# A change to a kernel

A Trainium2 kernel in raw Bass. Each change is traced through the code before it is run; then its result is given, and at the end why.

## The inputs

From the reference program:

~~~python
D_MODEL = 2048
BATCH = 1
SEQ = 256
DEPTH = 2
EXPAND = 2
D_INNER = EXPAND * D_MODEL
CONV_K = 4
EPS = 1e-6
LRU_WIDTH = D_INNER // 2
LRU_BLOCKS = 16
LRU_BLOCK = LRU_WIDTH // LRU_BLOCKS
LRU_C = 8.0
MLSTM_WIDTH = D_INNER - LRU_WIDTH
MLSTM_HEADS = 4
MLSTM_DV = MLSTM_WIDTH // MLSTM_HEADS
MLSTM_DQK = MLSTM_DV // 2
MLSTM_CHUNK = 64
MLSTM_GATE_IN = MLSTM_HEADS * (2 * MLSTM_DQK + MLSTM_DV)
EVEN_IN = LRU_WIDTH + MLSTM_WIDTH + D_INNER
SSD_HEADDIM = 64
SSD_HEADS = D_INNER // SSD_HEADDIM
SSD_GROUPS = 8
SSD_HPG = SSD_HEADS // SSD_GROUPS
SSD_STATE = 128
SSD_CHUNK = 128
SSD_CONV_DIM = D_INNER + 2 * SSD_GROUPS * SSD_STATE
SSD_IN = D_INNER + SSD_CONV_DIM + SSD_HEADS
N_EVEN = (DEPTH + 1) // 2
N_ODD = DEPTH // 2
HEAD_DIM = 128
ATTN_WIDTH = D_MODEL // 2
N_Q_HEADS = ATTN_WIDTH // HEAD_DIM
N_KV_HEADS = max(1, N_Q_HEADS // 4)
GQA_GROUP = N_Q_HEADS // N_KV_HEADS
KV_WIDTH = N_KV_HEADS * HEAD_DIM
WINDOW = 128
BLOCK = 128
GMLP_HEAD_DIM = 128
CHUNK = 128
def setup_inputs(seed=0):
    out = dict(first_inputs(seed))
    for name, value in second_inputs(seed + 1).items():
        if name != "x":
            out[name + "_2"] = value
    return out
def setup_inputs(seed=0):
    import zlib
    import numpy as np
    out = dict(_drawn_inputs(seed))
    spreads = {}
    factors = {'e_lru_ba': 8.0,
     'e_lru_bx': 8.0,
     'e_conv_m_b': 6.547,
     'e_m_norm': 3.795,
     'norm1_g_2': 3.575,
     'q_norm_g_2': 8.0,
     'k_norm_g_2': 8.0,
     'sink_2': 8.0,
     'sgu_ln_g_2': 8.0,
     'sgu_ln_b_2': 8.0,
     'b_s_2': 7.673,
     'attn_out_g_2': 5.511,
     'sgu_out_g_2': 6.337,
     'norm2_g_2': 5.491,
     'conv_b_2': 8.0}
    for name, (base, spread) in spreads.items():
        noise = np.random.default_rng([zlib.crc32(name.encode()), seed]).standard_normal(out[name].shape)
        drawn = base * np.exp(spread * noise) if base else spread * noise
        out[name] = __import__('jax').numpy.asarray(drawn.astype(out[name].dtype))
    for name, factor in factors.items():
        out[name] = (out[name] * factor).astype(out[name].dtype)
    return out
~~~

## The kernel

This version passes the check below. Parts that the changes do not touch are left out, as marked.

~~~python
import numpy as np
import concourse.bass as bass
from concourse import mybir
from concourse.alu_op_type import AluOpType as ALU
F32 = mybir.dt.float32
F32R = mybir.dt.float32r
ACT = mybir.ActivationFunctionType
AX = mybir.AxisListType.X
MUL, ADD, SUB, MAX, MIN = ALU.mult, ALU.add, ALU.subtract, ALU.max, ALU.min
P = 128
T = 256
D = 2048
# ... lines 13 to 22 left out
PARAMS = {
    "pa": [("e_norm", 16), ("cl_w", 64), ("cl_b", 16), ("cm_w", 64), ("cm_b", 16), ("lam", 16), ("ba", 16),
           ("bx", 16), ("mnorm", 16), ("o_norm", 16), ("bif", 2), ("wif", 256)],
    "pb": [("cw", 192), ("cb", 48), ("dtb", 1), ("alog", 1), ("dskip", 32), ("gnorm", 32), ("fnorm", 16),
# ... lines 27 to 31 left out
    at, o = {}, 0
    for name, n in PARAMS[kind]:
        at[name] = o
# ... lines 35 to 41 left out
    def wait_ge(self, sem, value):
        if value > self.known.get(sem, 0):
            self.e.wait_ge(sem, value)
            self.known[sem] = value
class Count:
    def __init__(self, sem):
        self.sem = sem
        self.n = 0
    def up(self, ins):
        ins.then_inc(self.sem, 1)
        self.n += 1
class Schedule:
    def __init__(self):
# ... lines 55 to 58 left out
        self.events = {}
# ... lines 60 to 75 left out
    def close(self):
# ... lines 77 to 82 left out
        for c, (src, col, blocks) in enumerate(self.chunks):
            half = (len(blocks) + 1) // 2
            for part in (0, 1):
# ... lines 86 to 88 left out
                for j, k in mine:
                    if k == len(self.jobs[j][2]) - 1:
                        kind, i, _ = self.jobs[j]
# ... lines 92 to 100 left out
    def at(self, kind, b):
        return self.ends.get((kind, b), ())
    def end_of(self, kind, i):
        return self.end[self.index[(kind, i)]]
    def done(self, kind, i):
        return self.job_done[self.index[(kind, i)]]
    def event(self, name, i, b):
        self.ends.setdefault((name, b), []).append(i)
        self.events[(name, i)] = b
# ... lines 110 to 130 left out
        self.ap, self.sem, self.turn, self.out, self.bank = ap, sem, turn, turn + 1, bank
        self.done = None
def schedule(I):
    S = Schedule()
# ... lines 135 to 149 left out
    xm = [("xm", x, I["w_e_in"][16 + x], h_(0)) for x in range(16)]
    S.group(*xm[:3])
    S.group(xm[3])
    for h in range(1, 4):
        for x in range(4):
            S.group(xm[h * 4 + x])
# ... lines 156 to 160 left out
    for n in range(16):
        S.group(("zl", n, I["w_e_in"][32 + n], h_(0)))
        S.group(("lru", n, I["w_e_in"][n], h_(0)))
    out("res", 0, lambda n: I["w_e_out"][n], y_(0, [*range(16, 32), *range(16)]))
    S.group(("dt", 0, I["w_o_in"][80], h_(1)))
    for g in range(8):
        S.group(("sB", g, I["w_o_in"][64 + g], h_(1)))
        S.group(("sC", g, I["w_o_in"][72 + g], h_(1)))
        for i in range(4):
            S.group(("sx", g * 4 + i, I["w_o_in"][32 + g * 4 + i], h_(1)))
        for i in range(4):
            S.group(("sz", g * 4 + i, I["w_o_in"][g * 4 + i], h_(1)))
    out("res", 1, lambda n: I["w_o_out"][n], y_(1, range(32)))
    for l in range(2):
        hl, w = h_(2 + 2 * l), lambda n: I["w_in2"][l * 28 + n]
        S.group(("K", l * 2, w(8), hl), ("K", l * 2 + 1, w(9), hl), ("V", l * 2, w(10), hl), ("V", l * 2 + 1, w(11), hl))
# ... lines 177 to 190 left out
            if half == 0:
                S.group(*js[:3])
                js = js[3:]
            for j in js:
                S.group(j)
            out("res", 3 + 3 * l + half, lambda n: I["w_down"][(l * 16 + n) * 2 + half],
                [("f", l, i) for i in range(22 * half, 22 * half + 22)])
# ... lines 198 to 213 stand in the diff
        S.event("attn", l, S.end_of("Q", l * 8 + 7) + 26)
        for i in range(8):
            S.event("sgt", l * 8 + i, s0 + 18 + i)
            S.event("sgm", l * 8 + i, max(S.end_of("gu", l * 8 + i) + (8 if i < 7 else 4), s0 + 22 + i))
    return S
def build(nc, I, out):
    S = schedule(I)
    NB = len(S.beats) + TAIL
    at, ends, ev = S.at, S.end_of, S.events
    sems = {}
    def sem(name):
        if name not in sems:
            sems[name] = nc.alloc_semaphore("s_" + name)
        return sems[name]
# ... lines 228 to 235 left out
    X_, _ = place("X", 16 * T)
    H_, _ = place("H", 32 * T, F32R)
# ... lines 238 to 244 left out
    IDN, _ = place("IDN", P)
    ONE, _ = place("ONE", P)
    CMK, _ = place("CMK", P)
    KC, _ = place("KC", 8)
    PAR = [place(f"PAR{i}", PARW)[0] for i in range(2)]
    RS_, _ = place("RS", T)
    SS_, _ = place("SS", T)
    SQ_, _ = place("SQ", T)
    RL_, _ = place("RL", T)
    halves, _ = place("halves", 64)
    gn5, _ = place("gn5", 64)
    small_, _ = place("small", 96)
    oA = (arena[0] + 63) // 64 * 64
    assert oA + 45 * KB <= nc.sbuf_usable_end, (oA, nc.sbuf_usable_end)
    X = [X_[:, i * T:(i + 1) * T] for i in range(16)]
# ... lines 260 to 265 left out
    rstd, ss, sq, rl = RS_[:, :], SS_[:, :], SQ_[:, :], RL_[:, :]
    def slots(name, n, kb, cols=T, dt=F32):
        return [place(f"{name}{i}", cols, dt, at=oA + (kb * KB if i == 0 else kb * KB + i * cols * 4))[0][:, :]
                for i in range(n)]
# ... lines 270 to 272 left out
    O_ = place("O_", 16 * T, at=oY + 16 * KB)[0]
    XS = [place(f"XS{i}", 16 * T, F32R, at=oY + (32 + 16 * i) * KB)[0] for i in range(2)]
    Vt = [V_[:, i * 512:(i + 1) * 512] for i in range(8)]
    Og = [O_[:, i * T:(i + 1) * T] for i in range(16)]
    Q = slots("Qs", 8, 0)
    K = slots("Ks", 8, 8)
    NMB = slots("NMB", 2, 16, 2 * T)
    xt = slots("xt", 2, 20)
    xm_s = slots("xms", 3, 23)
    xm_o = slots("xmo", 3, 26)
    v_s = slots("vs", 3, 29)
    E0, E1, em, dn = slots("E", 4, 32)
# ... lines 285 to 291 stand in the diff
    lr = slots("lr", 2, 7)
    li = slots("li", 2, 9)
    ll2 = slots("ll2", 2, 11)
    ls = slots("ls", 2, 13)
    lz = slots("lz", 3, 29) + slots("lz_", 1, 15)
    lt = slots("lt", 2, 20)
    ct = small_[:, 0:8]
# ... lines 299 to 308 left out
    sd_z = slots("sdz", 4, 32)
# ... lines 310 to 332 left out
    v2 = slots("v2", 2, 35)
# ... lines 334 to 350 left out
    for kind, i, _ in S.jobs:
# ... lines 352 to 356 left out
    last_in = [("lru", 15), ("sz", 31), ("gu", 7), ("fu", 43), ("gu", 15), ("fu", 87)]
    small = Banks(psM, [sem(f"bank{i}") for i in range(4)])
    qk_n = lambda kind, i: i // 2 * 10 + i % 2 if kind == "K" else i // 8 * 10 + 2 + i % 8
    NORM_LAYER = {0: 1, 2: 3, 4: 4, 5: 5}
    GAIN = {0: ("pa", "o_norm"), 2: ("pc0", "norm2"), 4: ("pc0", "nextn"), 5: ("pc1", "norm2")}
    py_done = {}
# ... lines 363 to 369 stand in the diff
            return dts
        if kind in ("K", "Q"):
            return qs[qk_n(kind, i) % 4]
        if kind in ("sB", "sC", "sx"):
            return sd_s[({"sB": 6 * i, "sC": 6 * i + 1, "sx": 6 * (i // 4) + 2 + i % 4}[kind]) % 3]
        if kind in ("gv", "gu"):
            return g_s[(i // 8 * 16 + (8 if kind == "gu" else 0) + i % 8) % 3]
        tiles, n = PLACE[kind]
        return tiles[i % n]
    def operand(key):
# ... lines 380 to 391 left out
        if a == 0:
            return (y, sem("yh_lo"), k - 15) if k >= 16 else (y, sem("yl_lo"), k + 1)
# ... lines 394 to 396 left out
    def pe(e):
# ... lines 398 to 400 left out
            ins.then_inc(sem("small"), 1)
# ... lines 402 to 456 left out
        def lstm(b):
# ... lines 458 to 470 left out
                gates_add(8 + i, K[i])
            for _ in at("gates", b - 2):
                use = take("gt")
                w.wait_ge(small["gate"].sem, small["gate"].out)
                for j in range(2):
                    for hf in range(2):
# ... lines 477 to 483 stand in the diff
                    ins = e.transpose(use.ap[:, hf * 4:hf * 4 + 4], ig[0:4, hf * P:(hf + 1) * P], IDN[0:4, 0:4])
                ready(use, ins)
            for h in at("head", b - 1):
                w.wait_ge(sem("ev"), evn[("k", h * 2 + 1)])
                for a in range(2):
                    use = take(("qk", h, a))
# ... lines 490 to 493 left out
            for h in at("head", b - 8):
# ... lines 495 to 498 left out
            for i in range(4):
                for h in at("head", b - 9 - i):
                    use = take(("pn", h, i))
                    last_v = small[("vt", h * 4 + 3)]
                    w.wait_ge(last_v.sem, last_v.out)
                    e.matmul(use.ap[:, 0:T], Vt[h * 2][:, i * P:(i + 1) * P], E0, start=True, stop=False)
# ... lines 505 to 513 stand in the diff
                e.matmul(use.ap[:, 0:T], LW[n % 4][:, 0:P], lxc[n % 3], start=True, stop=True)
                ready(use, e.matmul(use.ap[:, T:2 * T], LW[n % 4][:, P:2 * P], lxc[n % 3], start=True, stop=True))
        def norms(b):
            for r in at("res", b - 4):
                stage, n = divmod(r, 16)
                if n == 15 and stage in NORM_LAYER:
                    w.wait_ge(sem("ssq"), sum(1 for s in NORM_LAYER if s <= stage) * 16)
# ... lines 521 to 533 left out
        def ssd(b):
            for _ in at("dt", b - 8):
# ... lines 536 to 542 left out
            for g in at("cb", b):
                use = take(("cb", g))
# ... lines 545 to 567 left out
            for g in at("gnorm", b):
# ... lines 569 to 575 left out
        def attention(b):
# ... lines 577 to 588 left out
            for i in at("V", b - 3):
                use = take(("vv", i))
                w.wait_ge(sem("ev"), evn[("V", i)])
                for hf in range(2):
                    ins = e.transpose(use.ap[:, hf * P:(hf + 1) * P], v2[i % 2][:, hf * P:(hf + 1) * P], ident)
# ... lines 594 to 657 left out
    def act_prog(e):
        w = Waits(e)
        own = Count(sem("a_own"))
        copy = lambda o, i, scale=1.0: e.activation(o, i, ACT.Copy, scale=scale)
# ... lines 662 to 669 left out
        def root(use, o, scale, done):
            w.wait_ge(sem("small"), use.done)
# ... lines 672 to 676 left out
            e.activation(rl, use.ap[:, 0:T], ACT.Ln, bias=eps_c, scale=scale).then_inc(use.sem, 1)
            w.wait_ge(use.sem, use.out)
            e.activation(o, rl, ACT.Exp, scale=-0.5).then_inc(done, 1)
# ... lines 680 to 686 left out
        def halves_of(b):
            for x in at("xm", b):
# ... lines 689 to 691 left out
                half("xm", x)
            for y in at("v", b):
                if y >= 3:
                    w.wait_ge(sem("small"), small[("vt", y - 3)].done)
                half("v", y)
            for kind in ("o", "q", "k"):
                for i in at(kind, b):
                    half(kind, i)
            for n in at("z", b):
                if n >= 2:
                    for name in ("xm_conv0", "xm_conv1", "c_lo0", "c_lo1"):
# ... lines 703 to 709 stand in the diff
                w.wait_ge(sem("small"), small[("vt", 15)].done)
                if n >= 4:
                    w.wait_ge(sem("l_scan"), n - 3)
                half("zl", n)
            for n in at("lru", b):
                w.wait_ge(sem("small"), small[("qk", 3, 1)].done)
                if n >= 2:
                    w.wait_ge(sem("l_conv"), n - 1)
                half("lru", n)
            for _ in at("dt", b):
# ... lines 720 to 724 left out
            for g in at("sC", b):
                if g:
                    w.wait_ge(sem("x_conv0"), 2 * g)
                half("sC", g)
# ... lines 729 to 737 left out
            for n in at("sz", b):
                if n >= 4:
                    w.wait_ge(sem("s_y"), n - 3)
                half("sz", n)
# ... lines 742 to 745 left out
            for i in at("V", b):
                if i > 1:
                    w.wait_ge(sem("small"), small[("vv", i - 2)].done)
                half("V", i)
# ... lines 750 to 753 left out
                    w.wait_ge(sem("small"), small[("sc", i - 4, 1)].done)
# ... lines 755 to 769 left out
        def start():
# ... lines 771 to 781 left out
            own.up(e.activation(st2, st, ACT.Exp, scale=-1.0))
# ... lines 783 to 788 left out
        def lstm_in(b):
            for x in at("xm", b - 2):
                h, i = divmod(x, 4)
                w.wait_ge(sem("ev"), evn[("xm", x)])
                if h >= 2:
                    w.wait_ge(sem("big"), S.done("o", (h - 2) * 4 + 3))
                copy(operand(("m", h, i))[0][:, 0:T], xm_s[x % 3]).then_inc(sem("m_hi"), 1)
            for par_, off in ((0, 4), (1, 8)):
                for x in at("xm", b - off):
                    if x % 2 == par_:
                        w.wait_ge(sem(f"xm_conv{par_}"), x // 2 + 1)
                        w.wait_ge(sem(f"xm_act{par_}"), x // 2)
                        e.activation(xt[par_], xm_o[x % 3], ACT.Tanh, scale=0.5).then_inc(sem(f"xm_tanh{par_}"), 1)
                for x in at("xm", b - off - 2):
# ... lines 803 to 810 left out
                w.wait_ge(sem("small"), use.done)
# ... lines 812 to 814 left out
            for y in at("o", b - 2):
                w.wait_ge(sem("ev"), evn[("o", y)])
                e.activation(Og[y], Og[y], ACT.Tanh, scale=0.5).then_inc(sem("o_tanh"), 1)
        def gates(b):
            for _ in at("gates", b - 1):
                use = small["gate"]
                w.wait_ge(sem("small"), use.done)
                copy(gs[:, 0:16], use.ap[:, 0:16]).then_inc(use.sem, 1)
            for _ in at("gates", b - 3):
                use = small["gt"]
                w.wait_ge(sem("small"), use.done)
                e.activation(ig[0:4, :], use.ap[0:4, 0:T], ACT.Identity, bias=par("pa", "bif", 0, 1, 4))
                e.activation(gf[0:4, :], use.ap[0:4, T:2 * T], ACT.Identity,
                             bias=par("pa", "bif", 1, 1, 4)).then_inc(use.sem, 1)
                w.wait_ge(use.sem, use.out)
                own.up(e.activation(gz[0:4, :], gf[0:4, :], ACT.Abs))
                w.wait_ge(own.sem, own.n)
# ... lines 832 to 842 stand in the diff
        def heads(b):
            for h in at("head", b):
                w.wait_ge(sem("st_m0"), 16)
                w.wait_ge(sem("st_m1"), 16)
                if h >= 2:
                    w.wait_ge(sem("h_e"), h - 1)
# ... lines 849 to 851 left out
            for h in at("head", b - 4):
# ... lines 853 to 858 left out
            for h in at("head", b - 9):
                use = small[("pd", h)]
                w.wait_ge(sem("small"), use.done)
                if h >= 1:
                    w.wait_ge(small[("pn", h - 1, 3)].sem, small[("pn", h - 1, 3)].out)
                e.activation(dn, use.ap[:, 0:T], ACT.Abs).then_inc(use.sem, 1)
            for h in at("head", b - 22):
                w.wait_ge(sem("h_y"), 4 * h)
                root(small[("hc", h)], hr, 1.0 / 512, sem("h_rms"))
            for i in range(4):
                for h in at("head", b - 24 - i):
                    n = 4 * h + i
                    w.wait_ge(sem("h_y"), n + 1)
                    w.wait_ge(sem("big"), S.done("k", 7))
                    copy(YH[16 + n], hs[i], 0.25).then_inc(sem("yh_hi"), 1)
        def lru(b):
# ... lines 875 to 881 stand in the diff
                w.wait_ge(sem("z_act"), 16)
                e.activation(lt[n % 2], lz[n % 4], ACT.Tanh, scale=0.5).then_inc(sem("lz_tanh"), 1)
            for n in at("lru", b - 1):
                w.wait_ge(sem("small"), small[("qk", 3, 1)].done)
# ... lines 886 to 899 stand in the diff
                own.up(e.activation(r, r, ACT.Tanh))
                w.wait_ge(own.sem, own.n)
# ... lines 902 to 911 stand in the diff
                copy(YH[n], ll2[n % 2], 0.25).then_inc(sem("yl_hi"), 1)
        def norms(b):
            for r in at("res", b - 2):
                stage, n = divmod(r, 16)
                if stage in NORM_LAYER:
                    key, name = GAIN[stage]
# ... lines 918 to 932 left out
                            w.wait_ge(sem("small"), sum_done[("fin", n - 4)])
# ... lines 934 to 946 left out
        def ssd(b):
            q = slice(0, 64)
            for _ in at("dt", b - 2):
# ... lines 950 to 955 left out
                own.up(e.activation(dtv[q], dtv[q], ACT.Exp, scale=-1.0))
# ... lines 957 to 959 left out
            for _ in at("dt", b - 5):
                w.wait_ge(sem("dt_rows"), 1)
                e.dma_start(scr_c, dtz[q]).then_inc(sem("st_cs"), 16)
            for _ in at("dt", b - 9):
                use = small["dt"]
                w.wait_ge(sem("small"), use.done)
                copy(ncs, use.ap[:, 0:128], -1.0)
                copy(dtk, use.ap[:, 128:256], 0.5).then_inc(use.sem, 1)
            for kind, off, o in (("sB", 9, sd_b), ("sC", 11, sd_c)):
                for g in at(kind, b - off):
                    w.wait_ge(sem("bc_conv"), 2 * g + (kind == "sC") + 1)
                    w.wait_ge(sem("odd_act"), 4 * g + (kind == "sC"))
                    e.activation(sd_t[1], o, ACT.Tanh, scale=0.5).then_inc(sem("odd_tanh"), 1)
            for x in at("sx", b - 3):
                if x % 2 == 0:
                    w.wait_ge(sem("x_conv0"), x // 2 + 1)
                    w.wait_ge(sem("x_even"), x // 2)
                    e.activation(sd_t[0], sd_x[x % 8], ACT.Tanh, scale=0.5).then_inc(sem("x_tanh"), 1)
            for x in at("sx", b - 10):
                if x % 2 == 1:
                    w.wait_ge(sem("x_conv1"), x // 2 + 1)
                    w.wait_ge(sem("odd_act"), 4 * (x // 4) + 2 + x % 4 // 2)
                    e.activation(sd_t[1], sd_x[x % 8], ACT.Tanh, scale=0.5).then_inc(sem("odd_tanh"), 1)
            for n in at("sz", b - 2):
                w.wait_ge(sem("ev"), evn[("sz", n)])
                w.wait_ge(sem("sz_act"), n - 1) if n > 1 else None
                e.activation(sd_zt[n % 2], sd_z[n % 4], ACT.Tanh, scale=0.5).then_inc(sem("sz_tanh"), 1)
# ... lines 987 to 996 left out
                    w.wait_ge(sem("small"), use.done)
                    if g >= 2:
                        w.wait_ge(sem("small"), py_done[(g - 2) * 8 + 7])
# ... lines 1000 to 1003 left out
            for g in at("gsum", b):
# ... lines 1005 to 1008 left out
            for g in at("gnorm", b - 1):
                w.wait_ge(sem("s_n"), 4 * g)
                root(small[("gs", g)], sr, 0.25 / 512, sem("s_rms"))
            for i in range(4):
                for g in at("gnorm", b - 3 - i // 2):
# ... lines 1014 to 1019 left out
        def attention(b):
# ... lines 1021 to 1023 left out
                        w.wait_ge(sem("small"), small["fin2"].done)
# ... lines 1025 to 1033 left out
                    w.wait_ge(sem("small"), small["fin2"].done)
# ... lines 1035 to 1039 left out
            for i in at("V", b - 4):
                use = small[("vv", i)]
                w.wait_ge(sem("small"), use.done)
# ... lines 1043 to 1055 left out
                w.wait_ge(sem("small"), use.done)
                if i >= 2:
                    w.wait_ge(sem("small"), small[("pv", i - 2)].done)
# ... lines 1059 to 1062 left out
                w.wait_ge(sem("small"), use.done)
# ... lines 1064 to 1072 left out
        def gating(b):
            for kind in ("gv", "gu"):
                for i in at(kind, b - 3):
                    u = i // 8 * 16 + (8 if kind == "gu" else 0) + i % 8
                    w.wait_ge(sem("g_poly"), u + 1)
                    e.activation(g_t[u % 3], g_t[u % 3], ACT.Tanh, scale=GC).then_inc(sem("g_tanh"), 1)
            for l in at("sgu", b - 6):
                use = small[("mu", l)]
                w.wait_ge(sem("small"), use.done)
# ... lines 1082 to 1087 left out
                            w.wait_ge(sem("small"), sum_done[(("gvq", l), i - 4)])
# ... lines 1089 to 1094 left out
                w.wait_ge(sem("small"), use.done)
# ... lines 1096 to 1099 left out
                w.wait_ge(sem("small"), small[("gvq", l)].done if i < 4 else sum_done[(("suq", l), i - 4)])
# ... lines 1101 to 1111 left out
        def ffn(b):
            for p in at("fg", b - 4):
                w.wait_ge(sem("fg_conv"), p + 1)
                w.wait_ge(sem("fg_act"), p - 1) if p > 1 else None
                e.activation(f_t[p % 2], f_og[p % 2], ACT.Tanh, scale=0.5).then_inc(sem("fg_tanh"), 1)
# ... lines 1117 to 1123 left out
        done = AHEAD
        for b in range(NB):
# ... lines 1126 to 1132 left out
            gates(b)
            heads(b)
            lru(b)
# ... lines 1136 to 1140 left out
    def dve(e):
        w = Waits(e)
        own = Count(sem("d_own"))
        tt, ts, stt = e.tensor_tensor, e.tensor_scalar, e.scalar_tensor_tensor
# ... lines 1145 to 1148 left out
        def low(o, src, hi, scale, done):
            if isinstance(scale, float) and scale == 1.0:
                tt(o, src, hi.bitcast(F32), SUB).then_inc(done, 1)
            else:
                stt(o, src, scale, hi.bitcast(F32), MUL, SUB).then_inc(done, 1)
        def conv(o, s, key, wn, bn, n, stride, done):
            own.up(ts(o, s, par(key, wn, 3 * stride + n), par(key, bn, n), MUL, ADD))
            for k in (1, 2, 3):
                w.wait_ge(own.sem, own.n)
                ins = stt(o[:, k:T], s[:, 0:T - k], par(key, wn, (3 - k) * stride + n), o[:, k:T], MUL, ADD)
# ... lines 1159 to 1161 left out
        EVICTED = ("xm", "v", "o", "q", "k", "z", "zl", "lru", "dt", "sB", "sC", "sx", "sz", "K", "V", "Q", "gv", "gu",
                   "fg", "fu")
        LAYER = dict.fromkeys(("xm", "z", "zl", "lru"), 0) | dict.fromkeys(("dt", "sB", "sC", "sx", "sz"), 1)
        def evict(kind, i):
            o = place_of(kind, i)
            w.wait_ge(sem("half"), evn[(kind, i)])
            if kind == "k":
                stt(o, out_of(kind, i), 1.0 / 16, o, MUL, ADD).then_inc(sem("ev"), 1)
# ... lines 1170 to 1179 left out
            else:
                layer = 2 + 2 * (i // (2 if kind in ("K", "V") else 8))
# ... lines 1182 to 1215 left out
        def lstm_in(b):
            for x in at("xm", b - 3):
                h, i = divmod(x, 4)
                w.wait_ge(sem("m_hi"), x + 1)
                m, done, _ = operand(("m", h, i))
                low(m[:, T:2 * T], xm_s[x % 3], m[:, 0:T], 1.0, done)
            for x in at("xm", b - 2):
                if x % 2 == 0:
                    w.wait_ge(sem("ev"), evn[("xm", x)])
                    w.wait_ge(sem("c_lo1"), (x - 3) // 2 + 1) if x > 3 else None
                    conv(xm_o[x % 3], xm_s[x % 3], "pa", "cm_w", "cm_b", x, 16, sem("xm_conv0"))
            for par_, off in ((0, 5), (1, 9)):
                for x in at("xm", b - off):
                    if x % 2 == par_:
                        w.wait_ge(sem(f"xm_tanh{par_}"), x // 2 + 1)
                        o = xm_o[x % 3]
                        stt(o, xt[par_], 1.0, o, ADD, MUL).then_inc(sem(f"xm_act{par_}"), 1)
                for x in at("xm", b - off - 2):
                    if x % 2 == par_:
                        h, i = divmod(x, 4)
                        w.wait_ge(sem(f"c_hi{par_}"), x // 2 + 1)
                        m, done, _ = operand(("c", h, i))
                        low(m[:, T:2 * T], xm_o[x % 3], m[:, 0:T], 0.5, done)
        def gates(b):
            for _ in at("gates", b - 4):
# ... lines 1241 to 1243 left out
                own.up(stt(f, f, 0.0, z, MIN, SUB))
# ... lines 1245 to 1251 left out
                own.up(stt(G, G, -1.0, M, MUL, SUB))
                w.wait_ge(own.sem, own.n)
                ts(M, M, -1.0, None, MUL).then_inc(sem("gate_rows"), 1)
        def heads(b):
            for h in at("head", b - 3):
# ... lines 1257 to 1259 left out
                w.wait_ge(sem("small"), small[("pn", h - 1, 3)].done) if h else None
                ts(E0, nb[:, 0:T], ct[:, h:h + 1], 0.0, ADD, MIN)
                ts(E1[:, P:T], nb[:, P:T], ct[:, 4 + h:5 + h], 0.0, ADD, MIN).then_inc(sem("h_e"), 1)
            for h in at("head", b - 5):
# ... lines 1264 to 1267 left out
                    w.wait_ge(sem("small"), use.done)
# ... lines 1269 to 1272 left out
            for h in at("head", b - 10):
                w.wait_ge(small[("pd", h)].sem, small[("pd", h)].out)
                tt(dn, dn, em, MAX).then_inc(sem("h_den"), 1)
                w.wait_ge(sem("h_den"), h + 1)
                e.reciprocal(dn, dn).then_inc(sem("h_rec"), 1)
            for i in range(4):
                for h in at("head", b - 11 - i):
# ... lines 1280 to 1286 stand in the diff
                    n = 4 * h + i
# ... lines 1288 to 1297 stand in the diff
                    w.wait_ge(sem("yh_hi"), n + 1)
                    low(YL[16 + n], hs[i], YH[16 + n], 0.25, sem("yh_lo"))
        def lru(b):
# ... lines 1301 to 1315 stand in the diff
                w.wait_ge(own.sem, own.n)
                own.up(e.tensor_tensor_scan(l2, i, xc, 0.0, MUL, ADD))
# ... lines 1318 to 1324 stand in the diff
            for r in at("res", b - 3):
                stage, n = divmod(r, 16)
                if stage in NORM_LAYER:
                    key, name = GAIN[stage]
                    w.wait_ge(sem(key), 16)
                    w.wait_ge(sem("hh"), NORM_LAYER[stage] * 16 + n + 1)
                    low(HL[n], X[n], HH[n], par(key, name, n), sem("hl"))
            for r in at("res", b - 1):
                if r == 31:
                    w.wait_ge(sem("fin_rms"), 1)
                    for n in range(18):
                        if n < 16:
                            w.wait_ge(sem("res"), 17 + n)
                            stt(X[n], X[n], par("pb", "fnorm", n), fr, MUL, MUL).then_inc(sem("fin_x"), 1)
# ... lines 1339 to 1341 left out
        def ssd(b):
            q = slice(0, 64)
            for _ in at("dt", b - 4):
                s, v, o, z = (x[q] for x in (dts, dtv, dto, dtz))
                w.wait_ge(sem("dt_soft"), 1)
                own.up(stt(s, s, 0.0, v, MAX, ADD))
# ... lines 1348 to 1355 left out
            for kind, off, o in (("sB", 10, sd_b), ("sC", 12, sd_c)):
                for g in at(kind, b - off):
                    w.wait_ge(sem("odd_tanh"), 4 * g + (kind == "sC") + 1)
                    stt(o, sd_t[1], 1.0, o, ADD, MUL).then_inc(sem("odd_act"), 1)
            for x in at("sx", b - 2):
                if x % 2 == 0:
# ... lines 1362 to 1364 left out
                    conv(sd_x[x % 8], sd_s[(6 * g + 2 + i) % 3], "pb", "cw", "cb", x, 48, sem("x_conv0"))
            for x in at("sx", b - 4):
                if x % 2 == 0:
                    w.wait_ge(sem("x_tanh"), x // 2 + 1)
                    stt(sd_x[x % 8], sd_t[0], 1.0, sd_x[x % 8], ADD, MUL).then_inc(sem("x_even"), 1)
            for x in at("sx", b - 11):
                if x % 2 == 1:
                    w.wait_ge(sem("odd_tanh"), 4 * (x // 4) + 3 + x % 4 // 2)
                    stt(sd_x[x % 8], sd_t[1], 1.0, sd_x[x % 8], ADD, MUL).then_inc(sem("odd_act"), 1)
            for g in at("cb", b - 1):
                use, cb = small[("cb", g)], CBt[g % 2]
                w.wait_ge(sem("small"), use.done)
                w.wait_ge(sem("cmk"), 16)
                stt(cb[:, 0:P], use.ap[:, 0:P], 0.25, cmask, MUL, MUL)
                ts(cb[:, P:T], use.ap[:, P:T], 0.25, None, MUL)
                stt(cb[:, T:T + P], use.ap[:, T:T + P], 0.25, cmask, MUL, MUL).then_inc(use.sem, 1)
            for hd in at("shead", b):
                g, k = divmod(hd, 8)
                E = Et[hd % 3]
                w.wait_ge(sem("csb"), 16 * (g + 1))
                w.wait_ge(small["dt"].sem, small["dt"].out)
                w.wait_ge(sem("small"), py_done[hd - 3]) if hd > 2 else None
                ts(E[:, 0:T], csb[:, k * T:(k + 1) * T], ncs[:, hd:hd + 1], 0.0, ADD, MIN)
                ts(E[:, T:T + P], csb[:, k * T + P:(k + 1) * T], ncs[:, 64 + hd:65 + hd], 0.0, ADD, MIN).then_inc(sem("s_min"), 1)
            for hd in at("shead", b - 2):
                g, k = divmod(hd, 8)
                E, cb = Et[hd % 3], CBt[g % 2]
                w.wait_ge(sem("s_exp"), hd + 1)
                w.wait_ge(small[("cb", g)].sem, small[("cb", g)].out)
                stt(E[:, 0:T], E[:, 0:T], dtk[:, hd:hd + 1], cb[:, 0:T], MUL, MUL)
                stt(E[:, T:T + P], E[:, T:T + P], dtk[:, 64 + hd:65 + hd], cb[:, T:T + P], MUL, MUL).then_inc(sem("s_w"), 1)
            for hd in at("shead", b - 6):
                if hd % 2:
                    n = hd // 2
                    use, x = small[("py", n)], sd_x[n % 8]
                    w.wait_ge(sem("small"), use.done)
                    w.wait_ge(sem("gn5"), 1)
                    stt(x, x, gn5[:, n:n + 1], use.ap[:, 0:T], MUL, ADD).then_inc(use.sem, 1)
            for i in range(4):
                for g in at("gnorm", b - 2 - i // 2):
                    n = g * 4 + i
                    w.wait_ge(sem("s_rms"), g + 1)
                    stt(sd_x[n % 8], sd_x[n % 8], gn5[:, 32 + n:33 + n], sr, MUL, MUL).then_inc(sem("s_n"), 1)
            for i in range(4):
                for g in at("gnorm", b - 4 - i // 2):
# ... lines 1410 to 1412 left out
        def attention(b):
            for kind in ("K", "Q"):
                for i in at(kind, b - 7):
# ... lines 1416 to 1419 left out
                    stt(qs[a % 4], qs[a % 4], par(f"pc{l}", "kg" if kind == "K" else "qg"), qq[a % 4], MUL, MUL).then_inc(sem("q_n"), 1)
# ... lines 1421 to 1424 left out
                    w.wait_ge(sem("small"), use.done)
# ... lines 1426 to 1434 left out
            for i in at("Q", b - 15):
                l, hd = divmod(i, 8)
                c = [[sm_[i % 2 * 2 + r][:, j:j + 1] for j in range(8)] for r in range(2)]
                w.wait_ge(sem("small"), small[("pt", i - 2)].done) if i > 1 else None
                for r in range(2):
                    use = small[("sc", i, r)]
                    w.wait_ge(sem("small"), use.done)
                    stt(ax[i % 2 * 2 + r], use.ap[:, 0:T], float(P) ** -0.5, MSK[r], MUL, ADD).then_inc(use.sem, 1)
# ... lines 1443 to 1463 left out
            for i in range(8):
                for l in at("attn", b - 5 - i):
                    w.wait_ge(sem("at_rms"), l + 1)
                    stt(AT[i], AT[i], par(f"pc{l}", "aog", i), ar, MUL, MUL).then_inc(sem("at_n"), 1)
# ... lines 1468 to 1470 left out
        def gating(b):
            for kind, G in (("gv", GV), ("gu", GU)):
                for i in at(kind, b - 3):
# ... lines 1474 to 1476 left out
                    stt(G[i % 8], g_t[u % 3], 1.0, g_s[u % 3], ADD, MUL).then_inc(sem("gelu"), 1)
# ... lines 1478 to 1484 left out
            for k in range(4):
                for l in at("sgu", b - 15 - k):
                    w.wait_ge(sem("gv_rms"), l + 1)
                    w.wait_ge(sem("h5"), l + 1)
                    for i in (2 * k, 2 * k + 1):
                        w.wait_ge(sem(f"gv_c{i % 2}"), l * 4 + i // 2 + 1)
                        stt(GV[i], GV[i], h5[:, i:i + 1], gr, MUL, MUL).then_inc(sem("gv_n"), 1)
# ... lines 1492 to 1494 left out
                w.wait_ge(sem("small"), use.done)
# ... lines 1496 to 1503 left out
            for i in range(8):
                for u in at("sgm", b - 2 - i // 4):
                    if u % 8 == 7:
# ... lines 1507 to 1509 left out
                        stt(GU[i], GU[i], par(f"pc{l}", "sog", i), gr, MUL, MUL).then_inc(sem("gu_n"), 1)
# ... lines 1511 to 1515 left out
        def ffn(b):
# ... lines 1517 to 1523 left out
            for p in at("fg", b - 5):
                w.wait_ge(sem("fg_tanh"), p + 1)
                stt(f_og[p % 2], f_t[p % 2], 1.0, f_og[p % 2], ADD, MUL).then_inc(sem("fg_act"), 1)
# ... lines 1527 to 1530 left out
        def conv3(o, s, l, n, done):
# ... lines 1532 to 1534 left out
            own.up(stt(o[:, 1:T], s[:, 0:T - 1], par(key, "fw", n), o[:, 1:T], MUL, ADD))
            w.wait_ge(own.sem, own.n)
            stt(o[:, 0:T - 1], s[:, 1:T], par(key, "fw", 176 + n), o[:, 0:T - 1], MUL, ADD).then_inc(done, 1)
        start()
        done = AHEAD
        for b in range(NB):
# ... lines 1541 to 1546 left out
            gates(b)
            heads(b)
            lru(b)
# ... lines 1550 to 1554 left out
    def pool(e):
        w = Waits(e)
        own = Count(sem("p_own"))
        tt, ts = e.tensor_tensor, e.tensor_scalar
        steps = {}
        sq_read = []
        def step(ins, name):
            ins.then_inc(sem(name), 1)
            steps[name] = steps.get(name, 0) + 1
            sq_read[:] = [(sem(name), steps[name])]
        def sq_free():
            for s, v in sq_read:
                w.wait_ge(s, v)
        def fma(o, a, s, c, op0, op1):
            m = sq[:, 0:a.shape[-1]]
            sq_free()
            own.up(ts(m, a, s, None, op0))
            w.wait_ge(own.sem, own.n)
            return tt(o, m, c, op1)
        def conv(o, s, key, wn, bn, n, stride, done):
            own.up(ts(o, s, par(key, wn, 3 * stride + n), par(key, bn, n), MUL, ADD))
            for k in (1, 2, 3):
                w.wait_ge(own.sem, own.n)
                ins = fma(o[:, k:T], s[:, 0:T - k], par(key, wn, (3 - k) * stride + n), o[:, k:T], MUL, ADD)
# ... lines 1579 to 1581 left out
            step(ins, done)
        def squares(acc, tiles, done):
            own.up(tt(acc, tiles[0], tiles[0], MUL))
            sq_free()
            for x in tiles[1:]:
                w.wait_ge(own.sem, own.n)
                own.up(tt(sq, x, x, MUL))
                w.wait_ge(own.sem, own.n)
                ins = tt(acc, acc, sq, ADD)
                if x is not tiles[-1]:
                    own.up(ins)
            step(ins, done)
# ... lines 1594 to 1596 left out
                tt(fn[4 * part + 3], X[4 * part + 3], X[4 * part + 3], MUL).then_inc(sem("fn_sqp"), 1)
        def lstm(b):
            for x in at("xm", b - 2):
                if x % 2 == 1:
                    w.wait_ge(sem("pa"), 16)
                    w.wait_ge(sem("ev"), evn[("xm", x)])
                    w.wait_ge(sem("c_lo0"), (x - 3) // 2 + 1) if x >= 3 else None
# ... lines 1604 to 1614 stand in the diff
                conv(lxc[n % 3], ls[n % 2], "pa", "cl_w", "cl_b", n, 16, "l_conv")
        def norms(b):
            for r in at("res", b - 2):
                stage, n = divmod(r, 16)
                if stage in NORM_LAYER:
                    k = sum(1 for s in NORM_LAYER if s < stage)
                    w.wait_ge(sem("res"), r + 1)
                    if n == 0:
                        w.wait_ge(sem("small"), small[("ss", (1, 3, 4)[k - 1])].done) if k else None
                        step(tt(ss, X[n], X[n], MUL), "ssq")
                    else:
                        sq_free()
                        own.up(tt(sq, X[n], X[n], MUL))
                        w.wait_ge(own.sem, own.n)
                        w.wait_ge(sem("ssq"), k * 16 + n)
                        step(tt(ss, ss, sq, ADD), "ssq")
# ... lines 1631 to 1635 left out
        def ssd(b):
            for kind, k, o in (("sB", 0, sd_b), ("sC", 1, sd_c)):
                for g in at(kind, b - 2):
                    w.wait_ge(sem("pb"), 16)
                    w.wait_ge(sem("ev"), evn[(kind, g)])
                    w.wait_ge(sem("small"), small[("cb", g - 1)].done) if g else None
                    conv(o, sd_s[(6 * g + k) % 3], "pb", "cw", "cb", 32 + 8 * k + g, 48, "bc_conv")
            for x in at("sx", b - 2):
                if x % 2 == 1:
# ... lines 1645 to 1647 left out
                    conv(sd_x[x % 8], sd_s[(6 * g + 2 + i) % 3], "pb", "cw", "cb", x, 48, "x_conv1")
            for n in at("sz", b - 3):
                w.wait_ge(sem("sz_tanh"), n + 1)
                step(fma(sd_z[n % 4], sd_zt[n % 2], 1.0, sd_z[n % 4], ADD, MUL), "sz_act")
            for hd in at("shead", b - 7):
                if hd % 2:
                    n = hd // 2
                    w.wait_ge(small[("py", n)].sem, small[("py", n)].out)
                    w.wait_ge(sem("sz_act"), n + 1)
                    tt(sd_x[n % 8], sd_x[n % 8], sd_z[n % 4], MUL).then_inc(sem("s_y"), 1)
            for g in at("gsum", b):
                if g < 7:
                    w.wait_ge(sem("s_y"), 4 * g + 4)
                    w.wait_ge(sem("small"), small[("gs", g - 1)].done) if g else None
                    squares(sacc, [sd_x[(g * 4 + i) % 8] for i in range(4)], "s_ssq")
        def attention(b):
# ... lines 1664 to 1666 left out
                    w.wait_ge(sem("small"), small[("qr", a)].done)
# ... lines 1668 to 1680 left out
            for i in at("Q", b - 24):
                l, k = divmod(i, 8)
                w.wait_ge(small[("pv", i)].sem, small[("pv", i)].out)
                if k == 0:
                    w.wait_ge(sem("small"), small[("ac", l - 1)].done) if l else None
                    step(tt(aacc, AT[k], AT[k], MUL), "at_ssq")
                else:
                    sq_free()
                    own.up(tt(sq, AT[k], AT[k], MUL))
                    w.wait_ge(own.sem, own.n)
                    w.wait_ge(sem("at_ssq"), i)
                    step(tt(aacc, aacc, sq, ADD), "at_ssq")
# ... lines 1693 to 1703 left out
        def ffn(b):
            for p in at("fu", b - 2):
# ... lines 1706 to 1712 left out
                own.up(fma(o[:, 1:T], s[:, 0:T - 1], par(key, "fw", n), o[:, 1:T], MUL, ADD))
                sq_read[:] = [(own.sem, own.n)]
                w.wait_ge(own.sem, own.n)
                own.up(fma(o[:, 0:T - 1], s[:, 1:T], par(key, "fw", 176 + n), o[:, 0:T - 1], MUL, ADD))
                w.wait_ge(own.sem, own.n)
                w.wait_ge(sem("fg_act"), p + 1)
                step(tt(o, o, f_og[p % 2], MUL), "f_mul")
# ... lines 1720 to 1761 left out
    for c, (_, _, blk) in enumerate(S.chunks):
        kind, i, _ = S.jobs[blk[0][0]]
        first_chunk.setdefault((kind, i), c)
    with nc.Block() as block:
        @block.tensor
        def _(e):
            pe(e)
        @block.sync
        def _(e):
            sync(e)
        @block.scalar
        def _(e):
            act_prog(e)
        @block.vector
        def _(e):
            dve(e)
        @block.gpsimd
        def _(e):
# ... lines 1780 to 1848 left out
def kernel(**inputs):
# ... lines 1850 to 1853 left out
    I = {k: nc.dram_tensor("in_" + k, v.shape, F32, kind="ExternalInput").ap() for k, v in A.items()}
# ... lines 1855 to 1859 left out
~~~

## The check

Each version is built for the chip and then run in the instruction-level simulator with its race detector on. The run must end, and the outputs must be finite and agree with the reference within bounds. A version can fail by a data race, a semaphore race, a deadlock, NaN or inf, wrong values, a read of memory that it has not written, or a refusal by the build. The simulator fills memory that was never written with NaN and refuses most reads of bytes that still belong to an earlier tile. The race detector takes semaphore waits and drains, with what follows from them, as order. Queue order serves between TensorE's matmuls and transposes, except in the row-tile case below; on another engine it does not order a compute instruction's write after an earlier compute instruction's read, whatever the distance. It also counts as data races, when nothing orders them, two engines on one PSUM bank and 32-partition quadrant, reads included; two matmuls from different row tiles of one tiling mode into one bank and quadrant; and two Pool instructions in which different Q7 cores both read or both write the same 16 partitions, the cores being counted from each operand's start partition. A wait on an engine's compute instruction covers its earlier compute instructions. Most reads of SBUF or PSUM bytes last written under another tensor's name are refused, padding included.

## Change 1, to the kernel above

~~~diff
--- before.py
+++ after.py
@@ -198,16 +198,16 @@
     S.close()
     S.event("gates", 0, S.end_of("k", 7) + 3)
     for h in range(4):
-        S.event("head", h, S.events[("gates", 0)] + 9 + 16 * h)
+        S.event("head", h, S.events[("gates", 0)] + 11 + 16 * h)
     for g in range(8):
         x3 = S.end_of("sx", g * 4 + 3)
-        S.event("cb", g, S.end_of("sC", g) + 14)
+        S.event("cb", g, S.end_of("sC", g) + 16)
         S.event("csb", g, x3 + 4)
         S.event("xk", g, x3 + 13)
         for e in range(8):
             S.event("shead", g * 8 + e, x3 + 12 + (4 if g < 7 else 2) * e)
-        S.event("gsum", g, x3 + (48 if g < 7 else 34))
-        S.event("gnorm", g, x3 + (55 if g < 7 else 35))
+        S.event("gsum", g, x3 + (49 if g < 7 else 34))
+        S.event("gnorm", g, x3 + (57 if g < 7 else 35))
     for l in range(2):
         s0 = S.end_of("gv", l * 8 + 7) + 7
         S.event("sgu", l, s0)
@@ -285,7 +285,7 @@
     hs = slots("hs", 4, 36)
     hacc, hr = slots("hq", 2, 40)
     gs, ig, gf, gz, gG, gM, gon = slots("gg", 7, 36)
-    zb = slots("zb", 2, 43) + slots("zb_", 1, 22) + slots("zx", 6, 23)
+    zb = slots("zb", 2, 43) + slots("zb_", 1, 22) + slots("zx", 6, 23) + slots("zy", 1, 42)
     zt = slots("zt", 2, 20)
     LW = slots("LW", 4, 0)
     lxc = slots("lxc", 3, 4)
@@ -363,7 +363,7 @@
     sum_done = {}
     out_of = lambda kind, i: psG[S.index[(kind, i)] % NG][:, 0:T]
     out_2 = lambda kind, i: psG[S.index[(kind, i)] % NG][:, T:2 * T]
-    PLACE = {"xm": (xm_s, 3), "z": (zb, 9), "zl": (lz, 4), "lru": (ls, 2), "sz": (sd_z, 4), "V": (v2, 2),
+    PLACE = {"xm": (xm_s, 3), "z": (zb, 10), "zl": (lz, 4), "lru": (ls, 2), "sz": (sd_z, 4), "V": (v2, 2),
              "v": (v_s, 3), "o": (Og, 16), "q": (Q, 8), "k": (K, 8), "fg": (f_sg, 2), "fu": (f_su, 2)}
     def place_of(kind, i):
         if kind == "dt":
@@ -477,7 +477,7 @@
                         ins = e.transpose(use.ap[0:4, j * T + hf * P:j * T + (hf + 1) * P],
                                           gs[:, hf * 8 + j * 4:hf * 8 + j * 4 + 4], ident)
                 ready(use, ins)
-            for _ in at("gates", b - 7):
+            for _ in at("gates", b - 9):
                 use = take("ct")
                 w.wait_ge(sem("gate_rows"), 1)
                 for hf in range(2):
@@ -505,9 +505,9 @@
                     ready(use, e.matmul(use.ap[:, P:T], Vt[h * 2 + 1][:, i * P:(i + 1) * P], E1[:, P:T],
                                         start=False, stop=True))
             for h in at("head", b - 21):
-                w.wait_ge(sem("h_ssq"), h + 1)
+                w.wait_ge(sem("h_ssq"), 4 * h + 4)
                 colsum(("hc", h), hacc)
-            for n in at("lru", b - 10):
+            for n in at("lru", b - 12):
                 use = take(("pr", n))
                 w.wait_ge(sem("l_conv"), n + 1)
                 w.wait_ge(sem(f"lw{n % 4}"), 16 * (n // 4 + 1))
@@ -703,7 +703,9 @@
                         w.wait_ge(sem(name), 8)
                     w.wait_ge(sem("m_lo"), 16)
                 if n >= 9:
-                    w.wait_ge(sem("h_y"), n - 8)
+                    w.wait_ge(sem("gate_rows"), 1)
+                if n >= 10:
+                    w.wait_ge(sem("h_y"), n - 9)
                 half("z", n)
             for n in at("zl", b):
                 w.wait_ge(sem("small"), small[("qk", 3, 1)].done)
@@ -832,11 +834,11 @@
                 own.up(e.activation(gz[0:4, :], gz[0:4, :], ACT.Exp, scale=-1.0))
                 w.wait_ge(own.sem, own.n)
                 e.activation(gz[0:4, :], gz[0:4, :], ACT.Ln, bias=KC[0:4, 3:4]).then_inc(sem("gate_soft"), 1)
-            for _ in at("gates", b - 5):
+            for _ in at("gates", b - 8):
                 w.wait_ge(sem("gate_rows"), 1)
                 e.dma_start(scr_m[0], gM[0:4, :]).then_inc(sem("st_m0"), 16)
                 e.dma_start(scr_m[1], gG[0:4, :]).then_inc(sem("st_m1"), 16)
-            for _ in at("gates", b - 8):
+            for _ in at("gates", b - 10):
                 use = small["ct"]
                 w.wait_ge(sem("small"), use.done)
                 copy(ct, use.ap[:, 0:8]).then_inc(use.sem, 1)
@@ -875,7 +877,7 @@
             for n in at("z", b - 2):
                 w.wait_ge(sem("ev"), evn[("z", n)])
                 w.wait_ge(sem("z_act"), n - 1) if n > 1 else None
-                e.activation(zt[n % 2], zb[n % 9], ACT.Tanh, scale=0.5).then_inc(sem("z_tanh"), 1)
+                e.activation(zt[n % 2], zb[n % 10], ACT.Tanh, scale=0.5).then_inc(sem("z_tanh"), 1)
             for n in at("zl", b - 2):
                 w.wait_ge(sem("ev"), evn[("zl", n)])
                 w.wait_ge(sem("lz_act"), n - 1) if n > 1 else None
@@ -886,14 +888,14 @@
                 if n >= 4:
                     w.wait_ge(sem("small"), small[("pr", n - 4)].done)
                 e.dma_start(LW[n % 4], I["w_lru"][n]).then_inc(sem(f"lw{n % 4}"), 16)
-            for n in at("lru", b - 11):
+            for n in at("lru", b - 13):
                 use, r, i = small[("pr", n)], lr[n % 2], li[n % 2]
                 w.wait_ge(sem("small"), use.done)
                 w.wait_ge(sem("halves"), 1)
                 w.wait_ge(sem("l_scan"), n - 1) if n > 1 else None
                 e.activation(r, use.ap[:, 0:T], ACT.Tanh, bias=halves[:, n:n + 1], scale=0.5)
                 e.activation(i, use.ap[:, T:2 * T], ACT.Tanh, bias=halves[:, 16 + n:17 + n], scale=0.5).then_inc(use.sem, 1)
-            for n in at("lru", b - 13):
+            for n in at("lru", b - 15):
                 r, i, l2 = lr[n % 2], li[n % 2], ll2[n % 2]
                 w.wait_ge(sem("l_gate"), n + 1)
                 e.activation(i, r, ACT.Exp, scale=-1.0)
@@ -902,10 +904,10 @@
                 w.wait_ge(sem("yl_lo"), n - 1) if n > 1 else None
                 e.activation(l2, r, ACT.Ln, bias=tiny_c, scale=2.0)
                 e.activation(r, r, ACT.Ln, bias=one_c).then_inc(sem("l_ln"), 1)
-            for n in at("lru", b - 16):
+            for n in at("lru", b - 18):
                 w.wait_ge(sem("l_dif"), n + 1)
                 e.activation(lr[n % 2], lr[n % 2], ACT.Exp, scale=0.5).then_inc(sem("l_exp"), 1)
-            for n in at("lru", b - 19):
+            for n in at("lru", b - 21):
                 w.wait_ge(sem("l_scan"), n + 1)
                 w.wait_ge(sem("small"), small[("pn", 3, 3)].done)
                 w.wait_ge(sem("h_y"), 16)
@@ -1280,7 +1282,7 @@
                     use = small[("pn", h, i)]
                     w.wait_ge(sem("h_rec"), h + 1)
                     w.wait_ge(sem("small"), use.done)
-                    w.wait_ge(sem("yh_hi"), 4 * (h - 1) + i + 1) if h else None
+                    w.wait_ge(sem("yh_lo"), 4 * (h - 1) + i + 1) if h else None
                     tt(hs[i], use.ap[:, 0:T], dn, MUL).then_inc(use.sem, 1)
             for i in range(4):
                 for h in at("head", b - 23 - i):
@@ -1288,10 +1290,10 @@
                     w.wait_ge(sem("h_rms"), h + 1)
                     w.wait_ge(sem("z_act"), n + 1)
                     w.wait_ge(sem("o_tanh"), n + 1)
-                    stt(zb[n % 9], Og[n], 1.0, zb[n % 9], ADD, MUL)
+                    stt(zb[n % 10], Og[n], 1.0, zb[n % 10], ADD, MUL)
                     own.up(stt(hs[i], hs[i], par("pa", "mnorm", n), hr, MUL, MUL))
                     w.wait_ge(own.sem, own.n)
-                    tt(hs[i], hs[i], zb[n % 9], MUL).then_inc(sem("h_y"), 1)
+                    tt(hs[i], hs[i], zb[n % 10], MUL).then_inc(sem("h_y"), 1)
             for i in range(4):
                 for h in at("head", b - 25 - i):
                     n = 4 * h + i
@@ -1301,15 +1303,15 @@
             for n in at("zl", b - 3):
                 w.wait_ge(sem("lz_tanh"), n + 1)
                 stt(lz[n % 4], lt[n % 2], 1.0, lz[n % 4], ADD, MUL).then_inc(sem("lz_act"), 1)
-            for n in at("lru", b - 12):
+            for n in at("lru", b - 14):
                 r, i, xc = lr[n % 2], li[n % 2], lxc[n % 3]
                 w.wait_ge(small[("pr", n)].sem, small[("pr", n)].out)
                 ts(r, r, 1.0, halves[:, 32 + n:33 + n], ADD, MUL)
                 stt(xc, i, 1.0, xc, ADD, MUL).then_inc(sem("l_gate"), 1)
-            for n in at("lru", b - 15):
+            for n in at("lru", b - 17):
                 w.wait_ge(sem("l_ln"), n + 1)
                 tt(lr[n % 2], ll2[n % 2], lr[n % 2], SUB).then_inc(sem("l_dif"), 1)
-            for n in at("lru", b - 17):
+            for n in at("lru", b - 19):
                 r, i, xc, l2 = lr[n % 2], li[n % 2], lxc[n % 3], ll2[n % 2]
                 w.wait_ge(sem("l_exp"), n + 1)
                 own.up(tt(xc, r, xc, MUL))
@@ -1318,7 +1320,7 @@
                 w.wait_ge(own.sem, own.n)
                 w.wait_ge(sem("lz_act"), n + 1)
                 tt(l2, l2, lz[n % 4], MUL).then_inc(sem("l_scan"), 1)
-            for n in at("lru", b - 20):
+            for n in at("lru", b - 22):
                 w.wait_ge(sem("yl_hi"), n + 1)
                 low(YL[n], ll2[n % 2], YH[n], 0.25, sem("yl_lo"))
         def norms(b):
@@ -1604,11 +1606,19 @@
                     conv(xm_o[x % 3], xm_s[x % 3], "pa", "cm_w", "cm_b", x, 16, "xm_conv1")
             for n in at("z", b - 3):
                 w.wait_ge(sem("z_tanh"), n + 1)
-                step(fma(zb[n % 9], zt[n % 2], 1.0, zb[n % 9], ADD, MUL), "z_act")
-            for h in at("head", b - 15):
-                w.wait_ge(small[("pn", h, 3)].sem, small[("pn", h, 3)].out)
-                w.wait_ge(sem("small"), small[("hc", h - 1)].done) if h else None
-                squares(hacc, hs, "h_ssq")
+                step(fma(zb[n % 10], zt[n % 2], 1.0, zb[n % 10], ADD, MUL), "z_act")
+            for i in range(4):
+                for h in at("head", b - 12 - i):
+                    w.wait_ge(small[("pn", h, i)].sem, small[("pn", h, i)].out)
+                    if i == 0:
+                        w.wait_ge(sem("small"), small[("hc", h - 1)].done) if h else None
+                        step(tt(hacc, hs[0], hs[0], MUL), "h_ssq")
+                    else:
+                        sq_free()
+                        own.up(tt(sq, hs[i], hs[i], MUL))
+                        w.wait_ge(own.sem, own.n)
+                        w.wait_ge(sem("h_ssq"), 4 * h + i)
+                        step(tt(hacc, hacc, sq, ADD), "h_ssq")
             for n in at("lru", b - 2):
                 w.wait_ge(sem("ev"), evn[("lru", n)])
                 w.wait_ge(sem("l_scan"), n - 2) if n > 2 else None
~~~

### Trace

1. Hunks in order.
- Schedule: "head" moves from gates+9 to gates+11, "cb" from +14 to +16, "gsum" from +48 to +49 and "gnorm" from +55 to +57 (group 7 keeps its last two).
- `zb` gains `slots("zy", 1, 42)`, and `PLACE["z"]` becomes 10.
- PE: `ct` at gates+9, `hc` waits `h_ssq` at 4h+4, `pr` at lru+12.
- ACT: `z` half waits `gate_rows` (n>=9) and `h_y` n-9 (n>=10). The scr_m DMAs go to gates+8 and the ct copy to gates+10. z tanh uses n%10. The lru stages move by 2.
- DVE: the wait before writing `hs[i]` becomes `yh_lo`, `zb[n % 10]` is used, and the lru stages move by 2.
- Pool: `squares(hacc, hs, "h_ssq")` becomes four steps, one per i.

2. The new slot. With T=256 fp32, a tile is 1 KiB. `slots("gg", 7, 36)` puts gs, ig, gf, gz, gG, gM, gon at 36..42, and hacc and hr take 40 and 41. So zb[9] lies exactly on gon, and zb[0] and zb[1] are at 43 and 44. The end at 45 KiB stays inside the asserted `oA + 45 * KB`. Can z 9 overwrite gon while it is in use? The half of z 9 now waits `gate_rows` >= 1, raised by `ts(M, M, -1.0, None, MUL).then_inc(sem("gate_rows"), 1)`, the last gates instruction shown on DVE. A wait on that covers DVE's earlier uses of gon, and a fill of gon must precede those. The PE transposes printed read gs and `ig`, and the DMAs read gM and gG. Lines 1245 to 1251 and 479 to 482 are left out; no printed line reads gon after gate_rows.

3. Names at slot 42. z 9 is written by half and evict under zy0. It is then read by `zt` tanh, Pool's fma and DVE's stt, all through `zb[n % 10]`. For n=9 all four sites (PLACE, ACT, Pool, DVE) give index 9, and n=10 gives 0 at each. No site printed still has %9.

4. Ring reuse. z 10 overwrites zb[0] after `h_y` >= 1. That increment sits on `tt(hs[i], hs[i], zb[n % 10], MUL)` with n=0, the last reader. z 15 takes zb[5] after h_y >= 6, which is n=5. The count is right at both ends. z 2 to 8 sit in their first slots as before, under the n>=2 waits.

5. Can these waits deadlock? The old z 9 waited h_y >= 1, so it stood in ACT's stream after head 0's root, far past the gates stages; `gate_rows` comes from DVE at gates+4. For n>=10 the need drops by one z job while heads move 2 beats later. If a job takes about four beats (head spacing 16 for four tiles), z 14 needs h_y 5 two beats later than z 13 did before, but comes a job later itself. The slack grows.

6. The Pool block, h=0. At i=0, after pn(0,0).out, `step(tt(hacc, hs[0], hs[0], MUL), "h_ssq")` makes h_ssq 1. At i=1, sq_free waits h_ssq 1 (or a later z_act, which covers earlier Pool work). sq is then written with own, own is awaited, h_ssq >= 1 is awaited, and hacc is added, giving 2. i=3 gives 4. For h=3, i=0 waits hc(2).done, then steps to 13; i=3 waits 15 and steps to 16. PE waits 4h+4: 4, 8, 12, 16. A z fma between these steps goes through sq_free before it writes sq, and its own step replaces sq_read. Every sq write thus follows the previous sq read. All operands are full tiles in SBUF, starting on the same partition, so no two cores share a 16-partition group.

7. hacc overwrite: hc(h-1) is issued at head(h-1)+21, which is head h +5, before Pool's head h +12. hacc over gG for h=0: the DMA reads of gG and gM finish before ACT passes `st_m0` and `st_m1`. nb follows that, then E0, the pn matmuls, h_rec and DVE's pn write, which Pool awaits. Where DVE waits for nb is in the lines left out (1257 to 1259).

8. hs[i]: DVE's `low(YL[16 + n], hs[i], ...)` reads hs[i], and the next head's pn write must follow it. Formerly only the ACT copy was awaited. Now `yh_lo` >= 4(h-1)+i+1 is the low's own increment, at head h +9+i, before the write at head h +11+i on the same DVE stream. No self-wait arises. Since that low itself waited yh_hi, ACT's read is covered too. Pool's reads of hs precede DVE's rewrite at h+23: h_rms follows hc, which follows h_ssq 4h+4.

9. ct and the DMAs: gate_rows comes at gates+4, the scr_m DMAs at gates+8, the PE ct at +9, the copy at +10 and heads at +11. E0 reads ct at head+3 = gates+14. Build order holds, because `take("ct")` happens in PE's program, traced first.

10. lru. Pool's conv stays at +2, pr goes to 12, ACT to 13, gate to 14, ln to 15, dif to 17, exp to 18, scan to 19, yl_hi to 21 and low to 22: producer before consumer at each link. Ring loops: zl n waits l_scan n-3, seven jobs after lru n-4. The old 17 beats needed at least 3 beats a job, and 21 still exceeds 19. Conv n at +2 waits l_scan n-2, six jobs on: 6·3+2=20 against 19. lr, ll2 and LW have more room. The last lru's YL comes 22 beats after its end. PE's res work waits for it, but the chain needs only pr at +12 from PE. `out` is left out, and a group of more than one 32-block job reaches k=15 after that.

11. hc(3) and pr(0) keep their distance of three beats. No printed take gets a later consumer than before.

12. SSD. cb at sC+16 follows sC's DVE activation at +12, and its DVE consumer comes at +17, before shead's use at x3+14, about four jobs later. Pool's next sB conv waits cb(g-1), many jobs earlier. gsum at 49 follows Pool's last s_y (12+28+7=47). gnorm at 57 follows gsum. sd_x is free at about x3+62, before sx of group g+2 converts at about x3+70. How xk, py and gs interleave in the banks stands in left-out lines (545 to 567 and 569 to 575), so this is the least certain place.

13. Weighing. No printed line breaks. The riskiest new access is z 9's write over gon at slot 42, closed by `w.wait_ge(sem("gate_rows"), 1)`. Next is the split sum into hacc, closed by `4 * h + i` and PE's `4 * h + 4`. What remains is a bank-order deadlock in unseen SSD lines, possible but not indicated. The forecast is a pass.

Verdict before the run: it passes the check (chance of passing: 83 in 100).

### Result

The version passed the check. It also gave the right result on a Trainium2 chip.

## Why change 1 passed

A near version failed with a data race:

~~~text
RaceCondition: Single-core race (core 0)
WRITE(hs2_120) without proper synchronization with prior op READ(hs2_120) which is DVE instruction #340, but this WRITE is only synchronized with DVE instructions through #338.
Prior Instruction I-32808 : DVE TensorScalarPtr wait:S[s_yh_hi]>=3 out=[dt.float32r@Y_51_set+9472:[[16384, 128], [1, 256]]] in=[dt.float32@hs2_120_set:[[256, 128], [1, 256]], 0.25, dt.float32@Y_51_set+9216:[[16384, 128], [1, 256]]] op0=AluOpType.mult reverse0=False op1=AluOpType.subtract reverse1=False apply_transpose=False is_tensor_scalar_addr=False is_scalar_tensor_tensor=True is_tensor_tensor_scan=False negate_second_output=False  update:S[s_yh_lo]++1
[cut]
~~~

From that version to this one:

~~~diff
--- before.py
+++ after.py
@@ -1283,5 +1283,5 @@
                     w.wait_ge(sem("h_rec"), h + 1)
                     w.wait_ge(sem("small"), use.done)
-                    w.wait_ge(sem("yh_hi"), 4 * (h - 1) + i + 1) if h else None
+                    w.wait_ge(sem("yh_lo"), 4 * (h - 1) + i + 1) if h else None
                     tt(hs[i], use.ap[:, 0:T], dn, MUL).then_inc(use.sem, 1)
             for i in range(4):
~~~

The delicate place is the reuse of `hs[i]`. For head h-1, `low(YL[16 + n], hs[i], YH[16 + n], 0.25, sem("yh_lo"))` reads it on DVE at head h +9+i. `tt(hs[i], use.ap[:, 0:T], dn, MUL)` overwrites it at +11+i on the same queue.

By the stated checker rule, queue order off TensorE does not order a write after an earlier read. The near version waited only `yh_hi`, the ACT copy's count, which says nothing of the `low`. Its message names the pair's read: the TensorScalarPtr on `hs2_120`, with `S[s_yh_hi]>=3` and `s_yh_lo`++, is head 0, i=2. The next writer is head 1, i=2; it was synchronized only through #338, not #340.

The printed `yh_lo` wait of 4·0+2+1 = 3 is that `low`'s own increment. ACT's read is covered too, since the `low` waited `yh_hi` 3.

The earlier passing kernel also had the `yh_hi` wait. No printed wait protects it directly; likely another wait in the DVE stream happened to reach far enough, and the new beats moved it (which wait: not run). The `h_den` wait at +10 precedes the i=2 read at +11.

The trace in hindsight. Step 8 decided it: it ties the rewrite to the `low`'s own increment, at +9+i against +11+i, and notes that ACT's read is covered as well. Step 13 ranks the `gon` slot as riskiest, while the near run puts the fault at the `hs` reuse.

One detail is false: step 2 counts lines 479 to 482 as left out, but they stand in the diff, and none of them touches `gon`. 

Steps 2, 7, 10 and 12 lean on left-out lines: uses of `gon`, DVE's wait for `nb`, the three beats per job, and the small banks in the SSD part. Step 11's "distance of three beats" and step 12's "about x3+70" are not derivable from print. The result settles these doubts for this version only.

To carry over. When a change shifts stages in time, check for each reused buffer that a wait or an explicit drain, with what follows from it, orders the rewriting instruction after the last reader (by the reader's own increment or by that of a later compute instruction of its engine), even on the same Vector queue, and not just a neighbouring reader's count.
